# Placement and scratch buffer of the rank-one dot products in the decode-sample RWKV step

A Trainium2 kernel in Tile, reviewed for correctness before it was run.

## The reference

~~~python
import jax, jax.numpy as jnp
from jax import lax
import numpy as np
D_MODEL = 1024
BATCH = 1
SEQ = 512
DEPTH = 1
DEC_BATCH = 8
DEC_SEQ = 1
PAST_LEN = 4096
PAGE_SIZE = 128
RW_HEAD = 64
RW_HEADS = D_MODEL // RW_HEAD
D_RW = RW_HEADS * RW_HEAD
R_DECAY = 64
R_AAA = 64
R_GATE = 128
GN_EPS = 64e-5
D_LRU = D_MODEL
LRU_BLOCKS = 16
LRU_BS = D_LRU // LRU_BLOCKS
CONV_W = 4
LRU_C = 8.0
N_MEM = 256
XA_HEADS = 4
XA_HEAD = D_MODEL // XA_HEADS
D_FF = 4 * D_MODEL
ALPHA = (2 * DEPTH) ** 0.25
BETA = (8 * DEPTH) ** -0.25
LN_EPS = 1e-5
C_R = 0
C_K = C_R + D_RW
C_V = C_K + D_RW
C_W = C_V + D_RW
C_A = C_W + R_DECAY
C_G = C_A + R_AAA
N_SHIFT = C_G + R_GATE
C_U = N_SHIFT
C_Y = C_U + D_LRU
C_GATE = C_Y + D_LRU
N_IN = C_GATE + 2 * D_MODEL
kernel_name = 'rwkv7_rglru_gated_hybrid_step'
def _layer_norm(x, g, b):
    xf = x.astype(jnp.float32)
    mu = jnp.mean(xf, -1, keepdims=True)
    var = jnp.mean(jnp.square(xf - mu), -1, keepdims=True)
    return ((xf - mu) * lax.rsqrt(var + LN_EPS)).astype(x.dtype) * g + b
def _rwkv7_scan(r, w, k, v, a, b, s0):
    def step(s, inp):
        r_t, w_t, k_t, v_t, a_t, b_t = inp
        sa = jnp.einsum('bhvk,bhk->bhv', s, a_t)
        s = s * w_t[:, :, None, :] + sa[..., None] * b_t[:, :, None, :] + v_t[..., None] * k_t[:, :, None, :]
        y = jnp.einsum('bhvk,bhk->bhv', s, r_t)
        return s, y
    xs = (jnp.moveaxis(r, 1, 0), jnp.moveaxis(w, 1, 0), jnp.moveaxis(k, 1, 0),
          jnp.moveaxis(v, 1, 0), jnp.moveaxis(a, 1, 0), jnp.moveaxis(b, 1, 0))
    s, ys = lax.scan(step, s0, xs)
    return jnp.moveaxis(ys, 0, 1), s
def _rwkv7_branch(p_rw, p_prev, s0, l, W):
    f32 = jnp.float32
    ps = p_rw + W['mu_shift'][l] * (p_prev - p_rw)
    r = ps[..., C_R:C_K]
    k = ps[..., C_K:C_V]
    v = ps[..., C_V:C_W]
    xw = ps[..., C_W:C_A]
    xa = ps[..., C_A:C_G]
    xg = ps[..., C_G:N_SHIFT]
    w = -jax.nn.softplus(-(W['rw_w0'][l] + jnp.tanh(xw) @ W['rw_w2'][l])) - 0.5
    a = jax.nn.sigmoid(W['rw_a0'][l] + xa @ W['rw_a2'][l])
    g = jax.nn.sigmoid(xg) @ W['rw_g2'][l]
    hs = p_rw.shape[:-1] + (RW_HEADS, RW_HEAD)
    r = r.reshape(hs).astype(f32)
    k = k.reshape(hs).astype(f32)
    v = v.reshape(hs).astype(f32)
    a = a.reshape(hs).astype(f32)
    decay = jnp.exp(-jnp.exp(w.astype(f32))).reshape(hs)
    kk = k * W['rw_k_k'][l]
    kk = kk * lax.rsqrt(jnp.maximum(jnp.sum(kk * kk, -1, keepdims=True), 1e-24))
    k = k * (1.0 + (a - 1.0) * W['rw_k_a'][l])
    y, s = _rwkv7_scan(r, decay, k, v, -kk, kk * a, s0.astype(f32))
    mu = jnp.mean(y, -1, keepdims=True)
    var = jnp.mean(jnp.square(y - mu), -1, keepdims=True)
    y = (y - mu) * lax.rsqrt(var + GN_EPS) * W['rw_lnx_g'][l] + W['rw_lnx_b'][l]
    y = y + jnp.sum(r * k * W['rw_r_k'][l], -1, keepdims=True) * v
    y = y.reshape(p_rw.shape[:-1] + (D_RW,)).astype(p_rw.dtype) * g
    return y @ W['rw_proj'][l], s.astype(s0.dtype)
def _linear_scan(a, b, h0):
    b = b.at[:, 0].add(a[:, 0] * h0)
    def comb(left, right):
        al, bl = left
        ar, br = right
        return al * ar, ar * bl + br
    _, h = lax.associative_scan(comb, (a, b), axis=1)
    return h
def _rglru_branch(u, y_in, buf, h0, l, W):
    f32 = jnp.float32
    T = u.shape[1]
    ext = jnp.concatenate([buf.astype(u.dtype), u], axis=1)
    cw = W['lru_conv_w'][l]
    xc = W['lru_conv_b'][l] + ext[:, 0:T] * cw[0]
    for j in range(1, CONV_W):
        xc = xc + ext[:, j:j + T] * cw[j]
    new_buf = ext[:, T:]
    blk = xc.reshape(xc.shape[:-1] + (LRU_BLOCKS, LRU_BS))
    gr = jax.nn.sigmoid(jnp.einsum('btnd,nde->btne', blk, W['lru_wa'][l]).reshape(xc.shape) + W['lru_ba'][l])
    gi = jax.nn.sigmoid(jnp.einsum('btnd,nde->btne', blk, W['lru_wx'][l]).reshape(xc.shape) + W['lru_bx'][l])
    log_a = (-LRU_C * jax.nn.softplus(-W['lru_lambda'][l]) * gr).astype(f32)
    a = jnp.exp(log_a)
    bterm = jnp.sqrt(-jnp.expm1(2.0 * log_a)) * (gi * xc).astype(f32)
    h = _linear_scan(a, bterm, h0.astype(f32))
    y = h.astype(u.dtype) * jax.nn.gelu(y_in)
    return y @ W['lru_proj'][l], h[:, -1].astype(h0.dtype), new_buf.astype(buf.dtype)
def _mem_attention(x, k, v, wq, wo):
    q = (x @ wq).reshape(x.shape[:-1] + (XA_HEADS, XA_HEAD))
    s = jnp.einsum('bthd,bmhd->bhtm', q, k.astype(q.dtype)).astype(jnp.float32) * (XA_HEAD ** -0.5)
    p = jax.nn.softmax(s, axis=-1).astype(x.dtype)
    o = jnp.einsum('bhtm,bmhd->bthd', p, v.astype(x.dtype)).reshape(x.shape)
    return o @ wo
def _trunk(x, mem_k, mem_v, s_rw, s_shift, s_h, s_conv, W):
    o_rw_st, o_shift_st, o_h_st, o_conv_st = [], [], [], []
    for l in range(DEPTH):
        p = x @ W['w_in'][l]
        p_rw = p[..., :N_SHIFT]
        p_prev = jnp.concatenate([s_shift[l][:, None].astype(p.dtype), p_rw[:, :-1]], axis=1)
        o_rw, s_rw_l = _rwkv7_branch(p_rw, p_prev, s_rw[l], l, W)
        o_lru, h_l, conv_l = _rglru_branch(p[..., C_U:C_Y], p[..., C_Y:C_GATE], s_conv[l], s_h[l], l, W)
        gates = jax.nn.sigmoid(p[..., C_GATE:].reshape(p.shape[:-1] + (2, D_MODEL)) + W['mix_gate_b'][l])
        mix = (gates[..., 0, :] * o_rw + gates[..., 1, :] * o_lru) @ W['w_out_mix'][l]
        x = _layer_norm(ALPHA * x + mix, W['ln1_g'][l], W['ln1_b'][l])
        xa = _mem_attention(x, mem_k[l], mem_v[l], W['xa_wq'][l], W['xa_wo'][l])
        x = _layer_norm(ALPHA * x + xa, W['ln2_g'][l], W['ln2_b'][l])
        hdn = jnp.square(jax.nn.relu(x @ W['mlp_up'][l]))
        x = _layer_norm(ALPHA * x + hdn @ W['mlp_down'][l], W['ln3_g'][l], W['ln3_b'][l])
        o_rw_st.append(s_rw_l)
        o_shift_st.append(p_rw[:, -1].astype(s_shift.dtype))
        o_h_st.append(h_l)
        o_conv_st.append(conv_l)
    return x, (jnp.stack(o_rw_st, 0), jnp.stack(o_shift_st, 0), jnp.stack(o_h_st, 0), jnp.stack(o_conv_st, 0))
def setup_inputs(seed: int = 0) -> dict:
    key = jax.random.key(seed)
    ks = iter(jax.random.split(key, 64))
    def nrm(shape, scale):
        return jax.random.normal(next(ks), shape, jnp.float32) * scale
    def unif(shape, lo, hi):
        return jax.random.uniform(next(ks), shape, jnp.float32, lo, hi)
    L = DEPTH
    lam_s = unif((L, D_LRU), 0.9, 0.999) ** (1.0 / LRU_C)
    lru_lambda = jnp.log(lam_s) - jnp.log1p(-lam_s)
    return {
        'x_prompt': nrm((BATCH, SEQ, D_MODEL), 1.0),
        'x_sample': nrm((DEC_BATCH, DEC_SEQ, D_MODEL), 1.0),
        'mem_prompt': nrm((BATCH, N_MEM, D_MODEL), 1.0),
        'cache_mem_k': nrm((L, DEC_BATCH, N_MEM, XA_HEADS, XA_HEAD), 1.0),
        'cache_mem_v': nrm((L, DEC_BATCH, N_MEM, XA_HEADS, XA_HEAD), BETA),
        'state_rwkv': nrm((L, DEC_BATCH, RW_HEADS, RW_HEAD, RW_HEAD), 0.3),
        'state_rwkv_shift': nrm((L, DEC_BATCH, N_SHIFT), 1.0),
        'state_lru_h': nrm((L, DEC_BATCH, D_LRU), 0.5),
        'state_lru_conv': nrm((L, DEC_BATCH, CONV_W - 1, D_LRU), 1.0),
        'w_in': nrm((L, D_MODEL, N_IN), D_MODEL ** -0.5),
        'mu_shift': unif((L, N_SHIFT), 0.0, 1.0),
        'rw_w0': unif((L, D_RW), -6.0, -1.0),
        'rw_w2': nrm((L, R_DECAY, D_RW), 0.5 * R_DECAY ** -0.5),
        'rw_a0': nrm((L, D_RW), 0.5),
        'rw_a2': nrm((L, R_AAA, D_RW), 0.5 * R_AAA ** -0.5),
        'rw_g2': nrm((L, R_GATE, D_RW), R_GATE ** -0.5),
        'rw_k_k': 0.85 + nrm((L, RW_HEADS, RW_HEAD), 0.05),
        'rw_k_a': 1.0 + nrm((L, RW_HEADS, RW_HEAD), 0.05),
        'rw_r_k': nrm((L, RW_HEADS, RW_HEAD), 0.1),
        'rw_lnx_g': 1.0 + nrm((L, RW_HEADS, RW_HEAD), 0.05),
        'rw_lnx_b': nrm((L, RW_HEADS, RW_HEAD), 0.01),
        'rw_proj': nrm((L, D_RW, D_MODEL), D_RW ** -0.5),
        'lru_conv_w': nrm((L, CONV_W, D_LRU), CONV_W ** -0.5),
        'lru_conv_b': nrm((L, D_LRU), 0.01),
        'lru_wa': nrm((L, LRU_BLOCKS, LRU_BS, LRU_BS), LRU_BS ** -0.5),
        'lru_ba': nrm((L, D_LRU), 0.01),
        'lru_wx': nrm((L, LRU_BLOCKS, LRU_BS, LRU_BS), LRU_BS ** -0.5),
        'lru_bx': nrm((L, D_LRU), 0.01),
        'lru_lambda': lru_lambda,
        'lru_proj': nrm((L, D_LRU, D_MODEL), D_LRU ** -0.5),
        'mix_gate_b': nrm((L, 2, D_MODEL), 0.01),
        'w_out_mix': nrm((L, D_MODEL, D_MODEL), BETA * D_MODEL ** -0.5),
        'ln1_g': 1.0 + nrm((L, D_MODEL), 0.05),
        'ln1_b': nrm((L, D_MODEL), 0.01),
        'xa_wq': nrm((L, D_MODEL, D_MODEL), D_MODEL ** -0.5),
        'xa_wk': nrm((L, D_MODEL, D_MODEL), D_MODEL ** -0.5),
        'xa_wv': nrm((L, D_MODEL, D_MODEL), BETA * D_MODEL ** -0.5),
        'xa_wo': nrm((L, D_MODEL, D_MODEL), BETA * D_MODEL ** -0.5),
        'ln2_g': 1.0 + nrm((L, D_MODEL), 0.05),
        'ln2_b': nrm((L, D_MODEL), 0.01),
        'mlp_up': nrm((L, D_MODEL, D_FF), D_MODEL ** -0.5),
        'mlp_down': nrm((L, D_FF, D_MODEL), BETA * D_FF ** -0.5),
        'ln3_g': 1.0 + nrm((L, D_MODEL), 0.05),
        'ln3_b': nrm((L, D_MODEL), 0.01),
    }
def reference(x_prompt, x_sample, mem_prompt, cache_mem_k, cache_mem_v, state_rwkv, state_rwkv_shift,
              state_lru_h, state_lru_conv, w_in, mu_shift, rw_w0, rw_w2, rw_a0, rw_a2, rw_g2, rw_k_k,
              rw_k_a, rw_r_k, rw_lnx_g, rw_lnx_b, rw_proj, lru_conv_w, lru_conv_b, lru_wa, lru_ba, lru_wx,
              lru_bx, lru_lambda, lru_proj, mix_gate_b, w_out_mix, ln1_g, ln1_b, xa_wq, xa_wk, xa_wv,
              xa_wo, ln2_g, ln2_b, mlp_up, mlp_down, ln3_g, ln3_b):
    W = dict(w_in=w_in, mu_shift=mu_shift, rw_w0=rw_w0, rw_w2=rw_w2, rw_a0=rw_a0, rw_a2=rw_a2,
             rw_g2=rw_g2, rw_k_k=rw_k_k, rw_k_a=rw_k_a, rw_r_k=rw_r_k, rw_lnx_g=rw_lnx_g,
             rw_lnx_b=rw_lnx_b, rw_proj=rw_proj, lru_conv_w=lru_conv_w, lru_conv_b=lru_conv_b,
             lru_wa=lru_wa, lru_ba=lru_ba, lru_wx=lru_wx, lru_bx=lru_bx, lru_lambda=lru_lambda,
             lru_proj=lru_proj, mix_gate_b=mix_gate_b, w_out_mix=w_out_mix, ln1_g=ln1_g, ln1_b=ln1_b,
             xa_wq=xa_wq, xa_wo=xa_wo, ln2_g=ln2_g, ln2_b=ln2_b, mlp_up=mlp_up, mlp_down=mlp_down,
             ln3_g=ln3_g, ln3_b=ln3_b)
    bp = x_prompt.shape[0]
    dt = x_prompt.dtype
    mem_k_p = jnp.einsum('bmd,lde->lbme', mem_prompt, xa_wk).reshape(DEPTH, bp, N_MEM, XA_HEADS, XA_HEAD)
    mem_v_p = jnp.einsum('bmd,lde->lbme', mem_prompt, xa_wv).reshape(DEPTH, bp, N_MEM, XA_HEADS, XA_HEAD)
    z_rw = jnp.zeros((DEPTH, bp, RW_HEADS, RW_HEAD, RW_HEAD), dt)
    z_shift = jnp.zeros((DEPTH, bp, N_SHIFT), dt)
    z_h = jnp.zeros((DEPTH, bp, D_LRU), dt)
    z_conv = jnp.zeros((DEPTH, bp, CONV_W - 1, D_LRU), dt)
    y_prompt, (p_rw, p_shift, p_h, p_conv) = _trunk(x_prompt, mem_k_p, mem_v_p, z_rw, z_shift, z_h, z_conv, W)
    y_sample, (s_rw, s_shift, s_h, s_conv) = _trunk(x_sample, cache_mem_k, cache_mem_v, state_rwkv,
                                                    state_rwkv_shift, state_lru_h, state_lru_conv, W)
    return (y_prompt, y_sample, p_rw, p_shift, p_h, p_conv, mem_k_p, mem_v_p, s_rw, s_shift, s_h, s_conv)
_drawn_inputs = setup_inputs
def setup_inputs(seed=0):
    import zlib
    import numpy as np
    out = dict(_drawn_inputs(seed))
    spreads = {}
    factors = {'rw_lnx_g': 8.0,
     'rw_lnx_b': 57.114,
     'lru_ba': 8.0,
     'lru_bx': 8.0,
     'mix_gate_b': 8.0,
     'ln1_b': 5.429,
     'ln2_b': 5.341,
     'ln3_b': 5.683}
    for name, (base, spread) in spreads.items():
        noise = np.random.default_rng([zlib.crc32(name.encode()), seed]).standard_normal(out[name].shape)
        drawn = base * np.exp(spread * noise) if base else spread * noise
        out[name] = __import__('jax').numpy.asarray(drawn.astype(out[name].dtype))
    for name, factor in factors.items():
        out[name] = (out[name] * factor).astype(out[name].dtype)
    return out
~~~

## The kernel before

This version passed the check below.

Parts that the change does not touch are left out, as marked.

~~~python
from contextlib import ExitStack, contextmanager
import math
import concourse.bass as bass
import concourse.tile as tile
from concourse import mybir
from concourse.masks import make_identity
F32 = mybir.dt.float32
F32R = mybir.dt.float32r
AF = mybir.ActivationFunctionType
OP = mybir.AluOpType
AX = mybir.AxisListType
PSUM = bass.MemoryType.PSUM
DRAM = bass.MemoryType.DRAM
D = 1024
KT = D // 128
S = 512
NB = 8
T = S + NB
HA, HB = 256, 264
C = 64
NC_ = S // C
NSH = 3328
N_MEM = 256
XH = 4
XD = 256
ALPHA = 2.0 ** 0.25
LN_EPS = 1e-5
GN_EPS = 64e-5
KAPPA = -0.5 * math.exp(-0.5)
GC = math.sqrt(0.044715)
GS = math.sqrt(2.0 / math.pi)
def build(tc, d, dbg=None):
    nc = tc.nc
    ACT, DVE, POOL, SP = nc.scalar, nc.vector, nc.gpsimd, nc.sync
# ... lines 35 to 50 left out
    const = root.enter_context(tc.tile_pool(name="const", bufs=1))
    ps_mm = root.enter_context(tc.tile_pool(name="ps_mm", bufs=2, space=PSUM))
    ps_1 = root.enter_context(tc.tile_pool(name="ps_1", bufs=2, space=PSUM))
    ps_c = root.enter_context(tc.tile_pool(name="ps_c", bufs=1, space=PSUM))
    dram = root.enter_context(tc.tile_pool(name="dram", bufs=1, space=DRAM))
    wraw = root.enter_context(tc.tile_pool(name="wraw", bufs=2))
    wsp = root.enter_context(tc.tile_pool(name="wsp", bufs=3))
    def mmps():
        return ps_mm.tile([128, 2, 512], F32, tag="mm", name="mm")
    def ps1():
        return ps_1.tile([128, 512], F32, tag="ps", name="ps")
    def psc(s):
        return ps_c.tile([128, 512], F32, tag=f"ch{s}", name="ch")
# ... lines 64 to 68 left out
    def split_w(src, shape, pool):
        raws.append(raws.pop(0))
        raw = state.pop("early", None)
        if raw is None:
            raw = raws[-1].tile([128, *shape], F32, tag="wr", name="wr")
            SP.dma_start(out=raw, in_=src)
        h = pool.tile([128, *shape], F32R, tag="wh", name="wh")
        l = pool.tile([128, *shape], F32R, tag="wl", name="wl")
# ... lines 77 to 107 left out
    KK = [(k, k) for k in range(KT)]
    HT = T // 2
# ... lines 110 to 116 left out
    AHEAD = 2
# ... lines 118 to 164 left out
    HS = (slice(0, HA), slice(HA, T))
# ... lines 166 to 171 left out
    def prod(w, x, half, epi, ks=None, wsl=slice(0, 128)):
        ks = ks or KK
        if half is None:
            p = mm_full(w, x, HT, ks, wsl)
            epi(lambda t: v2(t), p[:, :, 0:HT])
        else:
            cs = HS[half]
            p = halfps()[:, 0:cs.stop - cs.start]
            mm3(p, (w[0][:, :, wsl], w[1][:, :, wsl]), x, ks, cs)
            epi(lambda t: t[:, cs], p)
    def v2(ap):
        return ap.rearrange("p (h n) -> p h n", h=2)
    ident = const.tile([128, 128], F32, name="ident")
    make_identity(nc, ident)
    xp = root.enter_context(tc.tile_pool(name="xp", bufs=1))
    xH = xp.tile([128, KT, T], F32R, name="xH")
    xL = xp.tile([128, KT, T], F32R, name="xL")
    X = (xH, xL)
    LR = root.enter_context(tc.tile_pool(name="LR", bufs=1))
    A = ExitStack()
    wk = A.enter_context(tc.tile_pool(name="wk", bufs=1))
# ... lines 193 to 214 left out
    PT = const.tile([128, nrow], F32, name="PT")
    off = {}
    pst = ExitStack()
    pin = pst.enter_context(tc.tile_pool(name="pin", bufs=1))
    stg = []
    for g in range(ng):
        if g % 4 == 0:
            sg = LR.tile([128, T], F32, tag="ti" if g else "tr", name="sg")
        stg.append(sg[:, g % 4 * 128:g % 4 * 128 + 128])
    xt = [pin.tile([128, 4, 256], F32, name=f"xt{c}") for c in range(4)]
    xs = pin.tile([NB, D], F32, name="xs")
    bd1 = wk.tile([128, 128], F32, name="bd1")
    bd64 = wk.tile([128, 128], F32, name="bd64")
    mask = wk.tile([128, 128], F32, name="mask")
    smask = wk.tile([128, S], F32, name="smask")
    eps_gn = const.tile([128, 1], F32, name="eps_gn")
    eps_ln = const.tile([128, 1], F32, name="eps_ln")
    tiny = const.tile([128, 1], F32, name="tiny")
# ... lines 233 to 242 left out
    for c in range(4):
        SP.dma_start(out=xt[c], in_=d["x_prompt"][0, :, c * 256:(c + 1) * 256].rearrange("(t p) n -> p t n", p=128))
        if c == 0:
            state["early"] = wraw.tile([128, KT, 128], F32, tag="wr", name="wr")
# ... lines 247 to 285 left out
    def dpar(name, w):
        return const.tile([128, w], F32, name=name)
# ... lines 288 to 297 left out
    lin_d = dram.tile([KT, 128, S], F32, name="lin_d")
    m1_d = dram.tile([KT, 128, T], F32, name="m1_d")
    x_d = dram.tile([KT, 128, T], F32, name="x_d")
    yrw_d = dram.tile([KT, 128, S], F32, name="yrw_d")
    gat_d = dram.tile([16, 128, T], F32, name="gat_d")
    lin_s = wk.tile([128, KT, NB], F32, name="lin_s")
    SLW = wk.tile([128, 3, KT, NB], F32, name="SLW")
    SU = wk.tile([128, KT, NB], F32, name="SU")
    SY = wk.tile([128, KT, NB], F32, name="SY")
    SX = wk.tile([128, KT, NB], F32, name="SX")
    SR = wk.tile([128, KT, NB], F32, name="SR")
    SI = wk.tile([128, KT, NB], F32, name="SI")
    OUTC = wk.tile([128, 9 * 26 + 9 * KT + 27 * KT], F32, name="OUTC")
    SP9 = OUTC[:, 0:234].rearrange("p (w t) -> p t w", t=26)
    HOUT = OUTC[:, 234:306].rearrange("p (w t) -> p w t", t=KT)
    COUT = OUTC[:, 306:522].rearrange("p (w j t) -> p w j t", j=3, t=KT)
    CB = PT[:, off["cbuf"]:off["cbuf"] + 192].rearrange("p (b j t) -> p b j t", b=NB, j=3)
    def late_params():
# ... lines 316 to 321 left out
        sp = LR.tile([128, T], F32, tag="a0", name="sp")
# ... lines 323 to 339 left out
    wk2 = A.enter_context(tc.tile_pool(name="wk2", bufs=1, reuse_waits="tile"))
    EO = A.enter_context(tc.tile_pool(name="EO", bufs=2, reuse_waits="tile"))
    E = A.enter_context(tc.tile_pool(name="E", bufs=1, reuse_waits="tile"))
    Cs = ExitStack()
    Cp = Cs.enter_context(tc.tile_pool(name="Cp", bufs=1, side="right"))
# ... lines 345 to 348 left out
    for i in range(2):
        m = wk.tile([128, S + 8], F32, name=f"mst{i}")
        DVE.memset(m[:, 0:1], 0.0)
        mst.append(m)
        m = wk.tile([128, S + 4], F32, name=f"ut{i}")
        DVE.memset(m[:, 0:3], 0.0)
        ut_.append(m)
        m = wk.tile([128, 2, 128], F32, name=f"bdw{i}")
        DVE.memset(m, 0.0)
        bdw.append(m)
        m = wk2.tile([128, NC_, C + 1], F32, name=f"Pt{i}")
# ... lines 360 to 362 left out
    for i in range(4):
        m = wk2.tile([128, 128], F32, name=f"Sbd{i}")
        DVE.memset(m, 0.0)
        Sbd.append(m)
    cdH = wk2.tile([128, T], F32R, name="cdH")
    cdL = wk2.tile([128, T], F32R, name="cdL")
    wz = wk2.tile([128, 2, 2, 128], F32R, name="wz")
    DVE.memset(wz[64:128, 0].bitcast(F32), 0.0)
    DVE.memset(wz[0:64, 1].bitcast(F32), 0.0)
    cd2 = wk2.tile([128, T], F32, name="cd2")
# ... lines 373 to 387 left out
    def et(tag, bufs=None, pool=None):
        if pool is LR:
            return LR.tile([128, T], F32, tag=tag, name=tag)[:, 0:S]
        return (pool or E).tile([128, S], F32, tag=tag, name=tag, bufs=bufs)
# ... lines 392 to 394 left out
    def u_code(ti):
        cd = cd2 if ti == 25 else LR.tile([128, T], F32, tag="ya", name="cd1")
# ... lines 397 to 430 left out
    def u_L(i):
# ... lines 432 to 442 left out
        def run_u(w):
# ... lines 444 to 450 left out
            xt_ = LR.tile([128, T], F32, tag="xc", name="xc")
            xc = xt_[:, 0:S]
            ACT.copy(v2(ut[:, 3:S + 3]), p[:, :, 0:HA])
            ACT.activation(v2(xc), p[:, :, 0:HA], AF.Identity, scale=par("conv_w", 24 + i),
                           bias=par("lru_conv_b", i))
            ACT.copy(SU[:, i, :], p[:, 1, HA:HB])
# ... lines 457 to 459 left out
            for jj in range(3):
                cw = par("conv_w", 8 * jj + i)
                DVE.scalar_tensor_tensor(xc, ut[:, jj:jj + S], cw, xc, op0=OP.mult, op1=OP.add)
                DVE.scalar_tensor_tensor(xt_[:, S:T], CB[:, :, jj, i], cw, xt_[:, S:T], op0=OP.mult, op1=OP.add)
            POOL.tensor_copy(SX[:, i, :], xt_[:, S:T])
            def gates():
                tr, ti = et("tr", pool=LR), et("ti", pool=LR)
                for n, (o, so, bb) in enumerate(((tr, SR, hba), (ti, SI, hbx))):
# ... lines 468 to 472 left out
                    yield
                DVE.scalar_tensor_tensor(xc, ti, 1.0, xc, op0=OP.add, op1=OP.mult)
                a0 = et("a0", pool=LR)
                ACT.activation(a0, tr, AF.Exp, scale=c4[:, i:i + 1], bias=c4[:, i:i + 1])
                ACT.activation(tr, tr, AF.Tanh, scale=c4h[:, i:i + 1], bias=c4h[:, i:i + 1])
                yield
                DVE.scalar_tensor_tensor(tr, a0, 1.0, tr, op0=OP.add, op1=OP.mult)
                DVE.tensor_scalar(a0, tr, -1.0, 1.0, op0=OP.mult, op1=OP.add)
                DVE.scalar_tensor_tensor(tr, a0, 1.0, tr, op0=OP.add, op1=OP.mult)
                yield
                ACT.activation(tr, tr, AF.Ln, bias=tiny)
                ACT.activation(tr, tr, AF.Exp, scale=0.5)
                DVE.scalar_tensor_tensor(xc, xc, 0.5, tr, op0=OP.mult, op1=OP.mult)
                DVE.tensor_tensor_scan(ti, a0, xc, 0.0, op0=OP.mult, op1=OP.add)
                yield
                POOL.tensor_copy(HOUT[:, 0, i:i + 1], ti[:, S - 1:S])
                DVE.scalar_tensor_tensor(ya, ya, 0.5, ti, op0=OP.mult, op1=OP.mult)
                POOL.dma_start(out=lin_d[i], in_=ya)
            later(lambda: side["queue"].append(gates()))
        wunit("w_in", NSH + i * 128, run_u)
    def u_G(i):
        def run(w):
            p = mm_full(w, X)
            t = EO.tile([128, T], F32, tag="gt", name="gt", bufs=1)
# ... lines 497 to 506 left out
    def stage_E1(J):
        Q = [pair[2 * J], pair[2 * J + 1]]
        for s, q in enumerate(Q):
            j = 2 * J + s
            js = slice(j * 128, (j + 1) * 128)
            wa2 = EO.tile([128, 128], F32, tag="wa2", name="wa2", bufs=1)
# ... lines 513 to 543 left out
    def stage_E2(j):
        q = pair[j]
        k, kk, sq, s1, ic = (q[n] for n in ("k", "kk", "sq", "s1", "ic"))
        bk = E.tile([128, NC_, 2, C], F32, tag="bk", name="bk")
# ... lines 548 to 557 left out
    def stage_E3(j):
        q = pair[j]
        Pt = pst_[j % 2]
        ar = EO.tile([128, NC_, 2, C], F32, tag="ar", name="ar")
        DL = EO.tile([128, NC_], F32, tag="DL", name="DL")
# ... lines 563 to 567 left out
    CJ = {}
    def stage_C1(j):
        q = pair[j]
        J, s = divmod(j, 2)
        if s == 0:
            CJ["SC"] = Cp.tile([128, 32, 128], F32, tag="SC", name="SC")
        SC = CJ["SC"]
# ... lines 575 to 591 left out
        BK = Cp.tile([128, NC_, 128], F32, tag=f"BK{s}", name="BK")
        UV = Cp.tile([128, NC_, 128], F32, tag=f"UV{s}", name="UV")
# ... lines 594 to 613 left out
    def stage_C2(J, fill):
        SC = CJ["SC"]
        Am = Cp.tile([64, 32, 32], F32, tag="Am", name="Am")
        Tm = Cp.tile([64, 32, 32], F32, tag="Tm", name="Tm")
        tmp = Cp.tile([64, 256], F32, tag="tmp", name="tmp")
# ... lines 619 to 653 left out
    def stage_chain(J):
        So = [None, None]
        PX, PU = psc(0), psc(1)
        Q = [pair[2 * J], pair[2 * J + 1]]
        Y2 = EO.tile([128, 2, S], F32, tag="y", name="y", bufs=1)
        for s in range(2):
            j = 2 * J + s
            Q[s]["g2"] = EO.tile([128, 128], F32, tag="g2", name="g2")
# ... lines 662 to 664 left out
        XS = Cp.tile([64, 256], F32, tag="tmp", name="XS")
# ... lines 666 to 712 left out
        for s in range(2):
# ... lines 714 to 719 left out
            so = Cp.tile([128, 64], F32, tag="so", name="so")
# ... lines 721 to 724 left out
    def stage_GN(J, hl=None):
        Q = [pair[2 * J], pair[2 * J + 1]]
        sqs = []
        for s, q in enumerate(Q):
# ... lines 729 to 733 left out
            sqs.append(et("a0", pool=LR) if s else et("v0") if J == 3 else
                       Cp.tile([128, 2, S], F32, tag="Tm", name="gsq")[:, 0])
# ... lines 736 to 762 left out
    def sample_lru():
        z = LR.tile([128, T], F32, tag="xc", name="sl")
# ... lines 765 to 774 left out
        DVE.scalar_tensor_tensor(t1, t2, 1.0, t1, op0=OP.add, op1=OP.mult)
        tc.keep_in_program_order(ACT.activation(t1, t1, AF.Ln, bias=tiny))
        tc.keep_in_program_order(ACT.activation(t1, t1, AF.Exp, scale=0.5))
        DVE.scalar_tensor_tensor(t3, SI, 1.0, SX, op0=OP.add, op1=OP.mult)
        DVE.scalar_tensor_tensor(t3, t3, 0.5, t1, op0=OP.mult, op1=OP.mult)
        h0 = par("h0", 0, 64).rearrange("p (b t) -> p t b", b=NB)
        DVE.tensor_tensor(t2, t2, h0, op=OP.mult)
        DVE.tensor_tensor(t2, t2, t3, op=OP.add)
        DVE.scalar_tensor_tensor(lin_s, yb, 0.5, t2, op0=OP.mult, op1=OP.mult)
        DVE.tensor_copy(HOUT[:, 1:9, :].rearrange("p b t -> p t b"), t2)
        POOL.tensor_copy(COUT[:, 1:9, 0:2, :], CB[:, :, 1:3, :])
        POOL.tensor_copy(COUT[:, 1:9, 2, :].rearrange("p b t -> p t b"), SU)
    sv_d = dram.tile([6, 64, 128], F32, name="sv_d")
    ysm_d = dram.tile([128, 64], F32, name="ysm_d")
    sr = {}
    def sample_vectors():
        m0, m1 = mst
        x3 = m0[:, 0:192].rearrange("p (j b) -> p j b", b=NB)
        t4, kk0, sq, icl, kp = (slot(m0, i) for i in range(3, 8))
        VS = m1[:, 0:384].rearrange("p (q b j) -> p q b j", q=6, b=NB)
        bvs = slot(m1, 6)
        sample_shift(x3, 0, 24)
        rs, ks_, vs = x3[:, 0:8], x3[:, 8:16], x3[:, 16:24]
        def vsv(q):
            return VS[:, q].rearrange("p b j -> p j b")
        DVE.tensor_scalar(t4, SLW[:, 0], 1.0, None, op0=OP.add)
        ACT.activation(vsv(1), t4, AF.Exp, scale=KAPPA)
        DVE.tensor_scalar(icl, SLW[:, 1], 0.5, 0.5, op0=OP.mult, op1=OP.add)
        DVE.tensor_tensor(kk0, ks_, bc(par("rw_k_k", 0, 8)), op=OP.mult)
        DVE.tensor_tensor(sq, kk0, kk0, op=OP.mult)
        yield
        p = ps1()
        PE.matmul(p[:, 0:64], bd1, sq.rearrange("p j b -> p (j b)"), start=True, stop=True)
        DVE.tensor_scalar(sq, p[:, 0:64].rearrange("p (j b) -> p j b", b=NB), 1e-24, None, op0=OP.max)
        ACT.activation(sq, sq, AF.Ln, scale=65536.0)
        ACT.activation(sq, sq, AF.Exp, scale=-0.5)
        DVE.scalar_tensor_tensor(kk0, sq, 256.0, kk0, op0=OP.mult, op1=OP.mult)
        DVE.tensor_scalar(vsv(0), kk0, -1.0, None, op0=OP.mult)
        DVE.tensor_tensor(vsv(2), kk0, icl, op=OP.mult)
        DVE.tensor_tensor(icl, icl, bc(par("rw_k_a", 0, 8)), op=OP.mult)
        DVE.tensor_tensor(icl, icl, bc(oka), op=OP.add)
        DVE.tensor_tensor(kp, icl, ks_, op=OP.mult)
        DVE.tensor_copy(vsv(3), kp)
        DVE.tensor_copy(vsv(4), vs)
        DVE.tensor_copy(vsv(5), rs)
        DVE.tensor_tensor(kp, kp, rs, op=OP.mult)
        DVE.tensor_tensor(kp, kp, bc(par("rw_r_k", 0, 8)), op=OP.mult)
        yield
        p = ps1()
        PE.matmul(p[:, 0:64], bd1, kp.rearrange("p j b -> p (j b)"), start=True, stop=True)
        DVE.tensor_tensor(bvs, p[:, 0:64].rearrange("p (j b) -> p j b", b=NB), vs, op=OP.mult)
        for g, n in ((0, 4), (4, 2)):
            p = ps1()
            for q in range(n):
                PE.transpose(p[0:64, q * 128:(q + 1) * 128], VS[:, g + q].rearrange("p b j -> p (b j)"), ident)
            VT = ut_[g // 4][0:64, 0:n * 128]
            ACT.copy(VT, p[0:64, 0:n * 128])
            SP.dma_start(out=sv_d[g:g + n].rearrange("q r n -> r q n"), in_=VT.rearrange("p (q n) -> p q n", q=n))
        SV = LR.tile([128, T], F32, tag="xc", name="SV")[:, 0:384].rearrange("p (q n) -> p q n", q=6)
        SP.dma_start(out=SV, in_=sv_d.rearrange("q r (h n) -> (r h) q n", h=2))
        sr.update(SV=SV, sa=m1[:, 448:512], sb=m1[:, 0:64], dots=m1[:, 64:66], bvs=bvs, sq=sq, kp=kp)
    def sample_rank1():
        SV = sr["SV"]
        t = LR.tile([128, T], F32, tag="a0", name="srk")
        for o, q_ in ((0, 2), (1, 3)):
            DVE.tensor_tensor(t[:, 64 * o:64 * o + 64], SV[:, q_], SV[:, 5], op=OP.mult)
            DVE.tensor_reduce(sr["dots"][:, o:o + 1], t[:, 64 * o:64 * o + 64], axis=AX.X, op=OP.add)
    def sample_step(i):
        SV, sa, sb = sr["SV"], sr["sa"], sr["sb"]
        n = slice(8 * i, 8 * i + 8)
        def rows(t):
            return t[:, 0:512].rearrange("p (v k) -> p v k", k=64)
        St = rows(LR.tile([128, T], F32, tag=("tr", "ti", "a0")[i % 3], name="st"))
        if i % 3 == 0:
            P1, kv_ = (rows(E.tile([128, 512], F32, tag=f"v{a}", name="sp")) for a in range(2))
        else:
            P = Cp.tile([128, 2, 512], F32, tag="Am" if i % 3 == 1 else "Tm", name="sp")
            P1, kv_ = rows(P[:, 0]), rows(P[:, 1])
        POOL.dma_start(out=St, in_=d["state_rwkv"][0, :, :, n, :].rearrange("b h v k -> (b h) v k"))
        def kax(q):
            return SV[:, q:q + 1, :].to_broadcast([128, 8, 64])
        def vax(ap):
            return ap.unsqueeze(2).to_broadcast([128, 8, 64])
        POOL.tensor_tensor(kv_, kax(3), vax(SV[:, 4, n]), op=OP.mult)
        POOL.tensor_tensor(P1, St, kax(0), op=OP.mult)
        POOL.tensor_tensor(St, St, kax(1), op=OP.mult)
        def rest():
            Sn = rows(E.tile([128, 512], F32, tag="ic", name="sn", bufs=2))
            DVE.tensor_reduce(sa[:, n], P1, axis=AX.X, op=OP.add)
            DVE.tensor_tensor(P1, St, kax(5), op=OP.mult)
            DVE.tensor_tensor(Sn, kax(2), vax(sa[:, n]), op=OP.mult)
            DVE.tensor_reduce(sb[:, n], P1, axis=AX.X, op=OP.add)
            (POOL if i in (1, 7) else DVE).tensor_tensor(St, St, kv_, op=OP.add)
            DVE.tensor_tensor(Sn, Sn, St, op=OP.add)
            def store():
                SP.dma_start(out=d["s_rw"][0, :, :, n, :].rearrange("b h v k -> (b h) v k"), in_=Sn)
            return store
        return rest
    steps, stores = [], []
    def sample_steps(c):
        if stores:
            stores.pop(0)()
        if 1 < c:
            stores.append(steps.pop(0)())
        if c < 8:
            steps.append(sample_step(c))
    def sample_rows():
        sa, sb, dots = sr["sa"], sr["sb"], sr["dots"]
        DVE.scalar_tensor_tensor(sb, sa, dots[:, 0:1], sb, op0=OP.mult, op1=OP.add)
        DVE.scalar_tensor_tensor(sb, sr["SV"][:, 4], dots[:, 1:2], sb, op0=OP.mult, op1=OP.add)
        SP.dma_start(out=ysm_d, in_=sb)
        yv = ysm_d.rearrange("(b h) v -> b (h v)", b=NB)
        sr["ytk"] = []
        for g in range(2):
            ytk = LR.tile([128, T], F32, tag="tr" if g else "ti", name="ytk")[0:NB, 0:512]
            POOL.dma_start(out=ytk, in_=yv[:, 512 * g:512 * g + 512])
            sr["ytk"].append(ytk)
    def sample_feat():
        p = ps1()
        for g, ytk in enumerate(sr["ytk"]):
            for j in range(4):
                PE.transpose(p[:, (4 * g + j) * NB:(4 * g + j + 1) * NB], ytk[:, j * 128:(j + 1) * 128],
                             ident[0:NB, 0:NB])
        sq, kp = sr["sq"], sr["kp"]
        ACT.copy(sq.rearrange("p j b -> p (j b)"), p[:, 0:64])
    def sample_norm(hl):
        sq, kp = sr["sq"], sr["kp"]
        p = ps1()
        PE.matmul(p[:, 0:64], bd64, sq.rearrange("p j b -> p (j b)"), start=True, stop=True)
# ... lines 904 to 916 left out
    def state_outs():
# ... lines 918 to 924 left out
        for g in range(5):
            n = min(128, 522 - g * 128)
            if g % 4 == 0:
                p = ps1()
                t = LR.tile([128, T], F32, tag="tr" if g else "ti", name="ot")
# ... lines 930 to 942 left out
    lin = {}
    pin_ = tc.keep_in_program_order
    def lin_load(k):
        t = LR.tile([128, T], F32, tag=("tr", "ti", "a0", "ya", "yb")[k % 5], name="rw")[:, 0:S]
        POOL.dma_start(out=t, in_=lin_d[k])
        lin[k] = t
    def lin_split(k):
        t = lin.pop(k)
        pin_(ACT.copy(xH[:, k, 0:S], t))
        pin_(DVE.tensor_tensor(xL[:, k, 0:S], t, xH[:, k, 0:S].bitcast(F32), op=OP.subtract))
        if k + 5 < KT:
            lin_load(k + 5)
    def lin_samples():
        pin_(ACT.copy(xH[:, :, S:T], lin_s))
        pin_(DVE.tensor_tensor(xL[:, :, S:T], lin_s, xH[:, :, S:T].bitcast(F32), op=OP.subtract))
    def u_lru(i):
        def run(w):
            t = LR.tile([128, T], F32, tag="ya" if i % 2 else "yb", name="gl")
# ... lines 961 to 965 left out
    kT_d = dram.tile([KT, 128, N_MEM], F32, name="kT_d")
    v_d = dram.tile([2, 128, D], F32, name="v_d")
    mem = {}
    def mem_load():
        mem["t"] = []
        for m in range(2):
            for a in range(2):
                t = E.tile([128, 512], F32, tag="ic" if m else "s1", name="mt", bufs=2)
                SP.dma_start(out=t, in_=d["mem_prompt"][0, m * 128:(m + 1) * 128, a * 512:(a + 1) * 512])
                mem["t"].append(t)
    def mem_rows():
        mem["h"], mem["l"] = [], []
        for k in range(0, KT, 2):
# ... lines 979 to 984 left out
            h = E.tile([128, 512], F32R, tag=("r0", "k0", "r1", "k1")[k // 2], name="mh")
            l = E.tile([128, 512], F32R, tag="kk" if k < 4 else "sq", name="ml", bufs=2)
# ... lines 987 to 990 left out
    def u_kv(nm, i):
        def run(w):
# ... lines 993 to 999 left out
            ft = (E.tile([128, 2, N_MEM], F32, tag="s1", name="ft", bufs=2) if i % 4 < 2 else
                  E.tile([128, 2, N_MEM], F32, tag=("bk", "kp")[i % 2], name="ft"))
# ... lines 1002 to 1028 left out
    CHU = ("LLVR", "LLRV", "LLRV")
    FILL = ((3, 4, 8, 18, 20, 21, 22), (3, 7, 9, 16, 28, 31), (3, 13, 23, 28))
# ... lines 1031 to 1038 left out
            else:
                u_rkv("rkv".index(c.lower()), 2 * J + 2 + c.isupper())
    CHU = [c.replace("L", "LL") for c in CHU]
    for i in range(KT):
        u_kv("xa_wk", i)
    for i in range(4):
        u_kv("xa_wv", i)
    for i in range(KT):
        u_lru(i)
    for i in range(4, KT):
        u_kv("xa_wv", i)
    n0 = len(units)
    prep(AHEAD)
    adv(4)
    late_params()
    adv(4)
    for i in range(KT):
        t = LR.tile([128, T], F32, tag="ya" if i % 2 else "yb", name="xf")
        POOL.tensor_tensor(t, xH[:, i, :].bitcast(F32), xL[:, i, :].bitcast(F32), op=OP.add)
        POOL.dma_start(out=x_d[i], in_=t)
    queue = side["queue"].append
    queue(stage_E1(0))
    adv(4)
    queue(stage_E2(0))
    for J in range(4):
        queue(stage_E3(2 * J))
        adv(1)
        drain()
        stage_C1(2 * J)
        queue(stage_E2(2 * J + 1))
        queue(stage_E3(2 * J + 1))
        adv(1)
        drain()
        stage_C1(2 * J + 1)
        if J < 3:
            stage_C2(J, {i: adv for i in FILL[J]})
            side["chain"] = stage_chain(J)
            side["every"] = (16, 16, 13)[J]
            queue(stage_E1(J + 1))
            n = len(CHU[J])
            adv(n - (2, 4, 4)[J])
            drain()
            queue(stage_E2(2 * J + 2))
            adv((2, 4, 4)[J])
            drain("chain")
            drain()
            queue(stage_GN(J))
            adv((1, 1, 1)[J])
    flush()
    mem_load()
    for k in range(5):
        lin_load(k)
    mem_rows()
    sv = sample_vectors()
    next(sv)
    def fills(n, *fs):
        def run():
            adv(n)
            for f in fs:
                f()
        return run
    step = lambda: next(sv, None)
    F3 = {2: fills(0, sample_lru), 12: fills(1, step), 17: fills(0, lin_samples), 25: fills(1, step),
          26: sample_rank1, 32: fills(2, lambda: sample_steps(0))}
    for k in range(KT):
        F3[(4, 5, 7, 8, 10, 11, 13, 14)[k]] = lambda k=k: lin_split(k)
    for i in (6, 9, 15, 18, 21, 24, 28, 30):
        F3[i] = fills(1)
    stage_C2(3, F3)
    side["every"] = 15
    side["chain"] = stage_chain(3)
    for c in range(9):
        adv(int(c < 8))
        sample_steps(c + 1)
    drain("chain")
    drain()
    stores.pop(0)()
    sample_rows()
    Cs.close()
    R = ExitStack()
    act2 = R.enter_context(tc.tile_pool(name="act2", bufs=1, reuse_waits="tile", side="right"))
    hl2 = act2.tile([128, KT, T], F32R, name="hl2")
    hl3 = act2.tile([128, KT, T], F32R, name="hl3")
    Y = (hl2, hl3)
    for i in range(6):
        t = LR.tile([128, T], F32, tag="ya" if i % 2 else "yb", name="rw")[:, 0:S]
        POOL.dma_start(out=t, in_=yrw_d[i])
        ACT.copy(hl2[:, i, 0:S], t)
        DVE.tensor_tensor(hl3[:, i, 0:S], t, hl2[:, i, 0:S].bitcast(F32), op=OP.subtract)
    side["queue"].append(stage_GN(3, Y))
    adv(1)
    drain()
    adv(1)
    sample_feat()
    adv(1)
    sample_norm(Y)
    state_outs()
    while state["run"] < n0:
        adv(1)
    flush()
    A.close()
    B = ExitStack()
    act = B.enter_context(tc.tile_pool(name="act", bufs=1, reuse_waits="tile"))
    ff0 = act.tile([128, KT, T], F32, name="ff0")
    q = act.tile([128, KT, T], F32, name="ff2")
    wx = B.enter_context(tc.tile_pool(name="wx", bufs=1, reuse_waits="tile"))
    raws[:] = [wraw, wraw, B.enter_context(tc.tile_pool(name="wraw2", bufs=1, reuse_waits="tile"))]
    sel = act.tile([64, KT, NB], F32, name="sel")
    DVE.tensor_reduce(sel[:, 0], ident[0:64, 0:64].rearrange("p (j b) -> p b j", b=NB), axis=AX.X, op=OP.add)
    DVE.tensor_scalar(sel[:, 0], sel[:, 0], 1.0 / KT, None, op0=OP.mult)
    DVE.tensor_copy(sel[:, 1:KT], sel[:, 0].unsqueeze(1).to_broadcast([64, KT - 1, NB]))
    avg = sel.rearrange("p j b -> p (j b)")
    state["x"] = [wx, None]
    B1 = ExitStack()
    kv = {}
    lnp = B.enter_context(tc.tile_pool(name="lnp", bufs=2, reuse_waits="tile"))
    at = B1.enter_context(tc.tile_pool(name="at", bufs=2, reuse_waits="tile", side="right"))
    def u_rw(i):
        def run(w, half=None):
            t = LR.tile([128, T], F32, tag="tr" if i % 2 else "ti", name="gt")
            m = LR.tile([128, T], F32, tag="a0" if i % 2 else "xc", name="m1")
            POOL.dma_start(out=t, in_=gat_d[i])
            POOL.dma_start(out=m, in_=m1_d[i])
            def epi(v, p):
                DVE.scalar_tensor_tensor(v(t), v(t), 1.0, p, op0=OP.add, op1=OP.mult)
                DVE.tensor_tensor(t, t, m, op=OP.add)
                ACT.activation(xH[:, i, :], t, AF.Identity, scale=0.5)
                DVE.scalar_tensor_tensor(xL[:, i, :], t, 0.5, xH[:, i, :].bitcast(F32),
                                         op0=OP.mult, op1=OP.subtract)
            prod(w, Y, half, epi)
        wunit("rw_proj", i * 128, run)
    def u_mix(i):
        def run(w, half=None):
            t = LR.tile([128, T], F32, tag="ya" if i % 2 else "yb", name="xr")
            cs = slice(0, T) if half is None else HS[half]
            POOL.dma_start(out=t[:, cs], in_=x_d[i][:, cs])
            def epi(v, p):
                DVE.scalar_tensor_tensor(v(ff0[:, i, :]), v(t), ALPHA, p, op0=OP.mult, op1=OP.add)
            prod(w, X, half, epi)
        wunit("w_out_mix", i * 128, run, (0, 0, 0, 0, 0, 1, 2, 2)[i])
    SCALE = XD ** -0.5
# ... lines 1180 to 1194 left out
    def u_wo(i):
        def run(w, half=None):
# ... lines 1197 to 1200 left out
            if half == 0 and i in begun:
                p = begun.pop(i)
                mm3(p, w, X, KK[4:], HS[0], first=False)
                epi(lambda t: t[:, HS[0]], p)
            else:
                prod(w, X, half, epi)
        wunit("xa_wo", i * 128, run, (0, 0, 0, 1, 2, 2, 0, 0)[i])
    def ln_stats(z, t0, n, wide=False):
# ... lines 1209 to 1213 left out
        st = lnp.tile([128, 2, 6], F32, tag="bst", name="bst")
# ... lines 1215 to 1218 left out
        mv = lnp.tile([128, 4], F32, tag="mv", name="mv")
# ... lines 1220 to 1224 left out
    def ln_tok(z, t0, n, par_):
        pp, mv = ln_stats(z, t0, n)
        xn = []
        for h in range(2):
            t = LR.tile([128, T], F32, tag=(("tr", "ti"), ("a0", "xc"))[par_][h], name="xn")[:, 0:512]
# ... lines 1230 to 1241 left out
    def ln_samples(z):
        zc = lnp.tile([128, KT, NB], F32, tag="zc", name="zc", bufs=1)
# ... lines 1244 to 1246 left out
        st = lnp.tile([64, 6], F32, tag="sst", name="sst", bufs=1)
        DVE.bn_stats(out=st, in_=p[0:64, 0:128])
        mv = lnp.tile([64, 6], F32, tag="smv", name="smv", bufs=1)
# ... lines 1250 to 1259 left out
        t = lnp.tile([64, 128], F32, tag="sxn", name="sxn", bufs=1)
# ... lines 1261 to 1298 left out
    def softmax(p, n, out):
        mx = at.tile([128, 4], F32, tag="mx", name="mx")
# ... lines 1301 to 1304 left out
    q_d = dram.tile([XH, NB, XD], F32, name="q_d")
    scs = at.tile([128, 2, XH, NB], F32, tag="scs", name="scs", bufs=1)
    junk = at.tile([128, XD], F32, tag="junk", name="junk", bufs=1)
# ... lines 1308 to 1317 left out
    def sample_query(h):
# ... lines 1319 to 1321 left out
        qs = at.tile([NB, XD], F32, tag="qs", name="qs", bufs=1)
        ACT.copy(qs, p[0:NB, 0:XD])
        ACT.dma_start(out=q_d[h], in_=qs)
        qb = at.tile([128, NB, XD], F32, tag="qb", name="qb", bufs=1)
# ... lines 1326 to 1334 left out
    prT = at.tile([128, 2, 32], F32, tag="prT", name="prT", bufs=1)
    POOL.memset(prT, 0.0)
    def sample_vload(h):
        vcs[h] = []
        for g in range(4):
            vc = at.tile([128, 2, 2, XD], F32, tag="vc", name="vc", bufs=4)
# ... lines 1341 to 1344 left out
    def sample_values(h):
# ... lines 1346 to 1348 left out
        pr = at.tile([NB, N_MEM], F32, tag="pr", name="pr", bufs=1)
# ... lines 1350 to 1360 left out
        ob = at.tile([128, 2 * XD], F32, tag="ob", name="ob", bufs=1)
# ... lines 1362 to 1371 left out
    def prompt_attention(h):
        eT = []
        pt = [psc(0), psc(1)]
        for t in range(4):
# ... lines 1376 to 1379 left out
            e = LR.tile([128, T], F32, tag="ya" if t % 2 else "yb", name="e")[:, 0:N_MEM]
# ... lines 1381 to 1383 left out
        for m in range(2):
            t = LR.tile([128, T], F32, tag=(("tr", "ti"), ("a0", "xc"))[h % 2][m], name="eT")[:, 0:S]
# ... lines 1386 to 1395 left out
    NF = 8
    def u_up(f, i):
        def run(w, half=None):
            hd = X[f % 2]
            r = LR.tile([128, T], F32, tag="ya" if i % 2 else "yb", name="r")
# ... lines 1401 to 1407 left out
    LEAD = 8
# ... lines 1409 to 1411 left out
    def slot(n):
        if n // 2 == len(ring) < 5:
            p = (wsp, wx, state["x"][1], wsp, wsp)[n // 2]
            ring.append((p.tile([128, KT, 128], F32R, tag="wh", name="wh"),
                         p.tile([128, KT, 128], F32R, tag="wl", name="wl")))
# ... lines 1417 to 1419 left out
    def raw_tile(src, shape):
# ... lines 1421 to 1425 left out
        else:
            raw = raw.tile([128, *shape], F32, tag="wr", name="wr")
        SP.dma_start(out=raw, in_=src)
        return raw
    def more_raws():
        for tg in ("wh", "wl"):
            spare.append(state["x"][1].tile([128, KT, 128], F32, tag=tg, name="wr"))
# ... lines 1433 to 1453 left out
    def u_pair(f, ip):
        c0 = f * 512 + ip * 256
        n0_ = len(blocks)
        def load():
# ... lines 1458 to 1460 left out
            s1, s2, s3, s4 = (LR.tile([128, T], F32, tag=tg, name="ws")[:, 0:512].rearrange("p (k n) -> p k n", k=4)
                              for tg in ("tr", "ti", "a0", "xc"))
            POOL.tensor_tensor(s1, a21, a22, op=OP.add)
            POOL.tensor_tensor(s2, s1, a11, op=OP.subtract)
# ... lines 1465 to 1470 left out
        def run():
# ... lines 1472 to 1474 left out
            ya, yb = (LR.tile([128, T], F32, tag=tg, name="r").rearrange("p (h n) -> p h n", h=2) for tg in ("ya", "yb"))
            p1, u2, w5, r = ya[:, 0], ya[:, 1], yb[:, 0], yb[:, 1]
            TT = slice(0, HT)
# ... lines 1478 to 1510 left out
    YT = []
    def y_sums(z):
        TH = tp.tile([128, 4, 4, HT], F32R, name="TH")
        TL = tp.tile([128, 4, 4, HT], F32R, name="TL")
        YT[:] = [(TH[:, i], TL[:, i]) for i in range(4)]
        ks = [(slice(k, k + 2), slice(4 + k, 6 + k)) for k in (0, 2)]
        ra, rb = ([LR.tile([128, T], F32, tag=tg, name="ts").rearrange("p (k n) -> p k n", k=2) for tg in tags]
                  for tags in (("tr", "a0"), ("ti", "xc")))
        def cut_(i, r):
            for (lo, hi), e in zip(ks, r):
                pin(ACT.copy(TH[:, i, lo], e))
                pin(DVE.tensor_tensor(TL[:, i, lo], e, TH[:, i, lo].bitcast(F32), op=OP.subtract))
        def diff(o, m, n):
            for k, e in enumerate(o):
                pin(DVE.tensor_tensor(e, m(k), n(k), op=OP.subtract))
        diff(ra, lambda k: z[:, ks[k][0], T1], lambda k: z[:, ks[k][0], T0])
        yield
        diff(rb, lambda k: z[:, ks[k][1], T1], lambda k: ra[k])
        yield
        cut_(0, ra)
        yield
        cut_(1, rb)
        yield
        diff(rb, lambda k: z[:, ks[k][1], T0], lambda k: rb[k])
        yield
        diff(ra, lambda k: z[:, ks[k][1], T1], lambda k: z[:, ks[k][0], T1])
        yield
        cut_(3, rb)
# ... lines 1539 to 1541 left out
    def u_up2(f, i):
# ... lines 1543 to 1550 left out
        def run(mid=None):
            hd = X[f % 2]
            r = v2(LR.tile([128, T], F32, tag="ya" if i % 2 else "yb", name="r"))
# ... lines 1554 to 1605 left out
    def norm(z, gn, bn, name):
        g = ln_samples_feat(z, gn, bn)
        def step():
            with pinned():
                next(g, None)
        return [lambda half=half: ln_feat(z, gn, bn, half, name) for half in range(2)], step
    def more():
        x = ExitStack()
        state["x"][1] = x.enter_context(tc.tile_pool(name="wx2", bufs=2, reuse_waits="tile"))
# ... lines 1615 to 1624 left out
    kv_ = Bk.enter_context(tc.tile_pool(name="kv", bufs=1, reuse_waits="tile"))
    kv["K"] = kv_.tile([128, KT, N_MEM], F32, name="KTt")
    kv["V"] = kv_.tile([128, 2, D], F32, name="Vt")
# ... lines 1628 to 1654 left out
    tp = Tx.enter_context(tc.tile_pool(name="tp", bufs=1, reuse_waits="tile"))
    ysg = y_sums(ff0)
    ys = lambda: next(ysg, None)
    nd = lambda n: lambda: need(n)
    halves((0, 0), 6, (1, 0), sm, (2, 0), sm, (3, 0), sm, (4, 0), sm, (5, 0), (0, 1), nd(2), (1, 1), nd(4), (2, 1),
           nd(6), (3, 1), more_raws, (4, 1), nd(8), (5, 1))
# ... lines 1661 to 1668 left out
    C_ = ExitStack()
    at = C_.enter_context(tc.tile_pool(name="cp", bufs=2, reuse_waits="tile"))
    gb = []
    for n in ("ln3_g", "ln3_b"):
        t = at.tile([128, D], F32, name=n, bufs=1)
# ... lines 1674 to 1677 left out
    for n in ("ln3_g", "ln3_b"):
        t = at.tile([64, 128], F32, name=n + "s", bufs=1)
# ... lines 1680 to 1684 left out
    def ln_out(half):
# ... lines 1686 to 1691 left out
        for i, t0 in enumerate((256 * half, 256 * half + 128)):
            last = half and i
            pp, mv = ln_stats(z3, t0, n, last)
            for h in range(2):
                hs = slice(512 * h, 512 * h + 512)
                t = LR.tile([128, T], F32, tag=(("tr", "ti"), ("a0", "xc"))[i % 2][h], name="xn")[:, 0:512]
# ... lines 1698 to 1716 left out
_INS = ['x_prompt', 'x_sample', 'mem_prompt', 'cache_mem_k', 'cache_mem_v', 'state_rwkv', 'state_rwkv_shift',
# ... lines 1718 to 1721 left out
_OUTS = [('y_prompt', (1, 512, 1024)), ('y_sample', (8, 1, 1024)), ('p_rw', (1, 1, 16, 64, 64)),
# ... lines 1723 to 1725 left out
def kernel(**inputs):
# ... lines 1727 to 1731 left out
    for name in _INS:
        a = _np.ascontiguousarray(inputs[name])
        arrays[f"in_{name}_dram"] = a
        d[name] = nc.dram_tensor(f"in_{name}_dram", a.shape, mybir.dt.from_np(a.dtype), kind="ExternalInput").ap()
    for i, (name, shape) in enumerate(_OUTS):
        d[name] = nc.dram_tensor(f"out_{i}_dram", shape, F32, kind="ExternalOutput").ap()
# ... lines 1738 to 1742 left out
~~~

## The change

The two per-row dot products of `sample_rank1` (b·r and k·r) are needed only by `sample_rows`, after all eight state steps. The change takes them out of the fill slots of `stage_C2(3, F3)` and issues them after the second state step, inside the loop that runs beside the last chain. Their scratch moves off tag `a0`, which `sample_step` rotates through for its state loads, to `xc`. The multiplies are pinned in program order so that the scheduler keeps them where they are written.

~~~diff
--- before.py
+++ after.py
@@ -834,11 +834,11 @@
         SP.dma_start(out=SV, in_=sv_d.rearrange("q r (h n) -> (r h) q n", h=2))
         sr.update(SV=SV, sa=m1[:, 448:512], sb=m1[:, 0:64], dots=m1[:, 64:66], bvs=bvs, sq=sq, kp=kp)
     def sample_rank1():
         SV = sr["SV"]
-        t = LR.tile([128, T], F32, tag="a0", name="srk")
+        t = LR.tile([128, T], F32, tag="xc", name="srk")
         for o, q_ in ((0, 2), (1, 3)):
-            DVE.tensor_tensor(t[:, 64 * o:64 * o + 64], SV[:, q_], SV[:, 5], op=OP.mult)
+            pin_(DVE.tensor_tensor(t[:, 64 * o:64 * o + 64], SV[:, q_], SV[:, 5], op=OP.mult))
             DVE.tensor_reduce(sr["dots"][:, o:o + 1], t[:, 64 * o:64 * o + 64], axis=AX.X, op=OP.add)
     def sample_step(i):
         SV, sa, sb = sr["SV"], sr["sa"], sr["sb"]
         n = slice(8 * i, 8 * i + 8)
@@ -1098,9 +1098,9 @@
                 f()
         return run
     step = lambda: next(sv, None)
     F3 = {2: fills(0, sample_lru), 12: fills(1, step), 17: fills(0, lin_samples), 25: fills(1, step),
-          26: sample_rank1, 32: fills(2, lambda: sample_steps(0))}
+          32: fills(2, lambda: sample_steps(0))}
     for k in range(KT):
         F3[(4, 5, 7, 8, 10, 11, 13, 14)[k]] = lambda k=k: lin_split(k)
     for i in (6, 9, 15, 18, 21, 24, 28, 30):
         F3[i] = fills(1)
@@ -1109,8 +1109,10 @@
     side["chain"] = stage_chain(3)
     for c in range(9):
         adv(int(c < 8))
         sample_steps(c + 1)
+        if c == 0:
+            sample_rank1()
     drain("chain")
     drain()
     stores.pop(0)()
     sample_rows()
~~~

## The check

The check is the build for the chip, then a run in the instruction-level simulator with its race detector on. The run must end, and the outputs must be finite and agree with the reference within bounds. The ways it can end:

A. it passes
B. a data race: two accesses to the same memory (SBUF, PSUM or DRAM) that nothing orders, a PSUM bank conflict among them
C. a semaphore race: a wait that different increments can meet, or an increment or clear that is not ordered with a wait and can change what the wait sees
D. deadlock or hang: instructions wait on each other for ever, whether the build finds the cycle, the simulator stops, or the run times out
E. NaN or inf turns up in an output or on the way
F. wrong values: finite, but they differ from the reference by more than the check allows
G. a read of memory that was never written or still holds another tile's data, or an access out of bounds
H. the build refuses the kernel: no space, an operand or instruction that the hardware rules do not allow, or a check of the builder such as low-precision accumulation
I. the chip stops the program with an error

## The review, before the run

**Scratch tile `t` (least trusted place).** The new line is `t = LR.tile([128, T], F32, tag="xc", name="srk")`. The pool is `LR = root.enter_context(tc.tile_pool(name="LR", bufs=1))`, and no visible `LR.tile` call passes `bufs`, so tag `xc` has one slot.

The slot's holder at this moment matters. `sample_vectors` ends with `SV = LR.tile([128, T], F32, tag="xc", name="SV")[:, 0:384]`, and its DMA fills that tile. The generator reaches that line at the fill at 25, before the loop. `SV` is therefore the tile that holds the only `xc` slot.

`t` gets a slot at its first write, the pinned `DVE.tensor_tensor(t[:, 64 * o:64 * o + 64], SV[:, q_], SV[:, 5], op=OP.mult)`. That write needs `SV` released, and the release needs every access to `SV` finished. The same instruction reads `SV[:, 2]` and `SV[:, 5]`, so it waits for itself.

More readers lie behind it:
- The second multiply reads `SV[:, 3]` and `SV[:, 5]`.
- `sample_step(2)` to `sample_step(7)` read `kax(0)`, `kax(1)`, `kax(2)`, `kax(3)`, `kax(5)` and `SV[:, 4, n]`.
- The `rest()` bodies of steps 0 to 7 also read `SV`. At `c == 0` only `sample_steps(0)` and `sample_steps(1)` have run, and neither has popped a `rest()`.
- `sample_rows` reads `sr["SV"][:, 4]`.

No order of instructions satisfies this. Pinning does not cause it and cannot cure it. The cycle is over slots, so it should be found when the kernel is built.

The old code put `t` on `a0`, a different slot, so `SV` stayed live while `t` was written. That is why the earlier version could run.

**If the slot were granted anyway.** `t` covers columns 0:128 and `SV` covers 0:384 in blocks of 64. The products would overwrite `SV[:, 0]` (−kk) and `SV[:, 1]` (decay), which steps 2 to 7 still need. A safe scratch would be columns 384:512 of the tile that `SV` already owns, since T = 520 leaves 136 columns free.

**Other tags.** State loads use `("tr", "ti", "a0")[i % 3]`. Steps 0 and 1 hold `tr` and `ti`, and step 2 takes `a0` only on the next trip. Keeping `a0` at the new place would have been legal, at the cost of delaying that load until the reductions end.

**`dots`, `sa`, `sb`.** All three are ranges of `m1`: columns 64:66, 448:512 and 0:64. They are disjoint, and the `VS` data they replace was transposed earlier. `dots` is read only by `sample_rows`, after the loop and both drains, so the later placement is in time.

**Calls and names.** `pin_` is assigned below the definition of `sample_rank1` but before its first call, so the closure resolves. The function runs once, at `c == 0`. Key 26 is gone from `F3` and nothing else visible relies on it.

**Shapes and numerics.** Both products have 64 columns per row and reduce to one column each, unchanged. The first write covers all that the reduction reads, so there is no uninitialised read. No activation function or PSUM bank is touched.

**Semaphores.** There are no hand-written increments or waits in the change; all waits come from the dependency tracker. A race would need that tracker to let `SV` go early.

Chances: A 4%, B 1%, C 1%, D 88%, E 1%, F 2%, G 2%, H 1%, I 0%.

Forecast: D.

## The result

The version deadlocked.

~~~text
DeadlockException: Deadlock detected!
Tile srk_7195 (needed by I-7196, InstTensorTensor from kernel.py::840) is waiting for a slot of tag 'xc' of pool 'LR' (bufs=1); all of that tag's slots are held by SV_6843.
Tile m1_8458 (needed by I-8460, InstDMACopy from kernel.py::1163) is waiting for a slot of tag 'a0' of pool 'LR' (bufs=1); all of that tag's slots are held by m1_8332.
Tile xr_8909 (needed by I-8910, InstDMACopy from kernel.py::1176) is waiting for a slot of tag 'yb' of pool 'LR' (bufs=1); all of that tag's slots are held by xr_8787.
Tile xr_8944 (needed by I-8945, InstDMACopy from kernel.py::1176) is waiting for a slot of tag 'ya' of pool 'LR' (bufs=1); all of that tag's slots are held by xr_8845.
Tile wr_8514 (needed by I-8515, InstDMACopy from kernel.py::74) is waiting for a slot of tag 'wr' (without tag= or offset=, a tile's tag is its name) of pool 'wraw' (bufs=2); all of that tag's slots are held by wr_8325, wr_8388.
Tile wh_8327 (needed by I-8329, InstTensorCopy from kernel.py::77) is waiting for a slot of tag 'wh' (without tag= or offset=, a tile's tag is its name) of pool 'wsp' (bufs=3); all of that tag's slots are held by wh_8252, wh_8258, wh_8264.
Tile mm_8398 (needed by I-8399, InstMatmult from kernel.py::39) is waiting for a slot of tag 'mm' (without tag= or offset=, a tile's tag is its name) of pool 'ps_mm' (bufs=2); all of that tag's slots are held by mm_8272, mm_8335.
Tile wr_8640 (needed by I-8641, InstDMACopy from kernel.py::74) is waiting for a slot of tag 'wr' (without tag= or offset=, a tile's tag is its name) of pool 'wraw2' (bufs=1); all of that tag's slots are held by wr_8451.
If the tiles on a line above must be live at the same time, raise bufs= for their tag or give some of them another tag.
  line 1740, in kernel: with tile.TileContext(nc) as tc:
~~~

## The repair

A later version passed the same check. Against the failing version:

~~~diff
--- before.py
+++ after.py
@@ -829,19 +829,19 @@
                 PE.transpose(p[0:64, q * 128:(q + 1) * 128], VS[:, g + q].rearrange("p b j -> p (b j)"), ident)
             VT = ut_[g // 4][0:64, 0:n * 128]
             ACT.copy(VT, p[0:64, 0:n * 128])
             SP.dma_start(out=sv_d[g:g + n].rearrange("q r n -> r q n"), in_=VT.rearrange("p (q n) -> p q n", q=n))
         SV = LR.tile([128, T], F32, tag="xc", name="SV")[:, 0:384].rearrange("p (q n) -> p q n", q=6)
         SP.dma_start(out=SV, in_=sv_d.rearrange("q r (h n) -> (r h) q n", h=2))
         sr.update(SV=SV, sa=m1[:, 448:512], sb=m1[:, 0:64], dots=m1[:, 64:66], bvs=bvs, sq=sq, kp=kp)
     def sample_rank1():
         SV = sr["SV"]
-        t = LR.tile([128, T], F32, tag="xc", name="srk")
+        t = LR.tile([128, T], F32, tag="a0", name="srk")
         for o, q_ in ((0, 2), (1, 3)):
             pin_(DVE.tensor_tensor(t[:, 64 * o:64 * o + 64], SV[:, q_], SV[:, 5], op=OP.mult))
             DVE.tensor_reduce(sr["dots"][:, o:o + 1], t[:, 64 * o:64 * o + 64], axis=AX.X, op=OP.add)
     def sample_step(i):
         SV, sa, sb = sr["SV"], sr["sa"], sr["sb"]
         n = slice(8 * i, 8 * i + 8)
         def rows(t):
             return t[:, 0:512].rearrange("p (v k) -> p v k", k=64)
         St = rows(LR.tile([128, T], F32, tag=("tr", "ti", "a0")[i % 3], name="st"))
~~~

## Why

The fault is the scratch line of `sample_rank1`: `t = LR.tile([128, T], F32, tag="xc", name="srk")`. The message gives tag `xc` of pool `LR` one slot (`bufs=1`). That slot already belongs to the tile that `sample_rank1` takes its operands from.

In code order the holder comes first. `sample_vectors` writes `SV = LR.tile([128, T], F32, tag="xc", name="SV")[:, 0:384]` and fills it by DMA. The last call of its generator in the visible code is the `step` at fill 25 of `stage_C2(3, F3)`, so `SV_6843` has the slot before the loop `for c in range(9)` starts. The waiter comes later: `sample_rank1()` runs at `c == 0`, after `sample_steps(1)`.

A tile gets its slot at its first write. For `srk_7195` that is the multiply of the first trip, `(0, 2)`, of `for o, q_ in ((0, 2), (1, 3))`. The message names it as I-7196, an `InstTensorTensor` from `kernel.py::840`.

I-7196 can start only when `SV_6843` has given up the slot. `SV_6843` gives it up only after its last accessor. I-7196 is itself an accessor, since it reads `SV[:, q_]` and `SV[:, 5]`. The instruction therefore waits for its own completion.

More accessors stand behind it in code order:
- the second multiply;
- the `rest()` bodies of all eight steps, none of which has been popped at `c == 0`;
- the state products of steps 2 to 7;
- `sr["SV"][:, 4]` in `sample_rows`.

No schedule satisfies this, so the build stops with `DeadlockException`.

The other lines of the message concern tiles that come later in the code: `m1`, `xr`, weight tiles and a PSUM tile. In each, the waiter and the holder are both further on than `srk_7195`. A likely path is that `dots` feeds `sample_rows`, then the sample columns of `Y`, then the `rw_proj` units that read `Y`. Some links lie in lines left out. That these lines are consequences fits the repair: apart from putting `srk` on `a0`, it changes nothing about those tags, and all the lines are gone.

The repair changes one line: the tag goes back to `a0`. `srk` then takes a slot other than `SV`'s, and `SV` can stay live while the products are formed. In the visible code the next taker of `a0` is the state tile of step 2, issued on the following trip. It waits for the two reductions, and they do not depend on it. This is a cure: the cycle is gone and the version passed.

Three other parts of the change stayed in the passing version and have nothing to do with the fault:
- the move from fill 26 into the loop;
- the `pin_` on the multiply;
- the removal of key 26 from `F3`.

The kernel before the change also used `a0`, at the old place, and passed.

The evidence does not settle whether another way out would work. A second slot for `xc`, as the message suggests, would need space that is not shown. Columns 384:512 of the tile that `SV` owns would need no further slot. Both are not run.

## On a chip

Nothing reaches a chip, because the build finds the cycle and produces no program. If the slot were shared anyway, the code shows that columns 0:128 of `srk` would overwrite `SV[:, 0]` and `SV[:, 1]`, which steps 2 to 7 still read, so the sample states would be wrong; this rests on the code alone and is not run.

## The review in hindsight

The forecast was right in letter and in cause. The deciding step was to ask who holds the single `xc` slot when `t` is first written, and to see that the writer also reads the holder: "The same instruction reads `SV[:, 2]` and `SV[:, 5]`, so it waits for itself." The message names the same pair, `srk_7195` and `SV_6843`.

Two side remarks were borne out by the repair. "Pinning does not cause it and cannot cure it" holds: the passing version keeps `pin_`, and the failing version deadlocked with it. "Keeping `a0` at the new place would have been legal" holds too, since that is the repair.

The alternative offered, columns 384:512 of the tile of `SV`, remains untested. The review did not trace what would queue up behind the first cycle, which the forecast did not need.

## What to carry to other kernels

When a scratch tile moves to another tag, list what holds that tag's slots at the scratch's first write and when each holder is last accessed. If the tag has one slot and the instruction that first writes the new tile also reads the holder, it waits for itself, and no reordering or pinning can help. In a long deadlock message, look first for the pair that comes earliest in the code; here the lines about later tiles all went away with a one-word change of tag.
